# A change to a kernel

A Trainium2 kernel in Tile. Each change is traced through the code before it is run; then its result is given, and at the end why.

## The inputs

From the reference program:

~~~python
D_MODEL = 1024
BATCH = 1
SEQ = 512
DEPTH = 2
GRID_W = 64
CTX_LEN = 256
N_MIXERS = 2
N_CONV_LAYERS = (DEPTH + N_MIXERS - 1) // N_MIXERS
N_ATTN_LAYERS = DEPTH // N_MIXERS
HEAD_DIM = 128
N_HEADS = D_MODEL // HEAD_DIM
N_KV_HEADS = N_HEADS // 4
GQA_GROUP = N_HEADS // N_KV_HEADS
QKV_DIM = (N_HEADS + 2 * N_KV_HEADS) * HEAD_DIM
ROPE_THETA = 10000.0
ROPE_FREQS = HEAD_DIM // 4
Q_BLOCK = 128
D_FF = 2816
CONV_WIDTH = 3
N_SUBLAYERS = 3
N_MOD = 3
NORM_EPS = 1e-6
MACARON_WEIGHT = 0.5
kernel_name = "hybrid_conv_gqa_macaron_dit"
_drawn_inputs = setup_inputs
def setup_inputs(seed: int = 0) -> dict:
    key = jax.random.key(seed)
    ks = jax.random.split(key, 20)
    d, f = D_MODEL, D_FF
    nrm = jax.random.normal
    return {
        "x": nrm(ks[0], (BATCH, SEQ, d), jnp.float32),
        "c": nrm(ks[1], (BATCH, d), jnp.float32),
        "ctx": nrm(ks[2], (BATCH, CTX_LEN, d), jnp.float32),
        "c_ctx": nrm(ks[3], (d,), jnp.float32),
        "ada_w": nrm(ks[4], (DEPTH, d, N_SUBLAYERS * N_MOD * d), jnp.float32) * (0.5 * d ** -0.5),
        "ada_b": nrm(ks[5], (DEPTH, N_SUBLAYERS * N_MOD * d), jnp.float32) * 0.02,
        "norm_g": 1.0 + 0.02 * nrm(ks[6], (DEPTH, N_SUBLAYERS, d), jnp.float32),
        "final_g": 1.0 + 0.02 * nrm(ks[7], (d,), jnp.float32),
        "ffn_w_in": nrm(ks[8], (DEPTH, 2, d, 2 * f), jnp.float32) * d ** -0.5,
        "ffn_w_out": nrm(ks[9], (DEPTH, 2, f, d), jnp.float32) * f ** -0.5,
        "conv_w_in": nrm(ks[10], (N_CONV_LAYERS, d, 3 * d), jnp.float32) * d ** -0.5,
        "conv_w": nrm(ks[11], (N_CONV_LAYERS, CONV_WIDTH, d), jnp.float32) * CONV_WIDTH ** -0.5,
        "conv_w_out": nrm(ks[12], (N_CONV_LAYERS, d, d), jnp.float32) * d ** -0.5,
        "attn_w_qkv": nrm(ks[13], (N_ATTN_LAYERS, d, QKV_DIM), jnp.float32) * d ** -0.5,
        "attn_q_g": 1.0 + 0.02 * nrm(ks[14], (N_ATTN_LAYERS, HEAD_DIM), jnp.float32),
        "attn_k_g": 1.0 + 0.02 * nrm(ks[15], (N_ATTN_LAYERS, HEAD_DIM), jnp.float32),
        "attn_w_o": nrm(ks[16], (N_ATTN_LAYERS, N_HEADS * HEAD_DIM, d), jnp.float32) * (N_HEADS * HEAD_DIM) ** -0.5,
    }
def setup_inputs(seed=0):
    import zlib
    import numpy as np
    out = dict(_drawn_inputs(seed))
    spreads = {}
    factors = {'ctx': 5.278, 'norm_g': 4.064, 'final_g': 2.861, 'attn_q_g': 8.0, 'attn_k_g': 8.0}
    for name, (base, spread) in spreads.items():
        noise = np.random.default_rng([zlib.crc32(name.encode()), seed]).standard_normal(out[name].shape)
        drawn = base * np.exp(spread * noise) if base else spread * noise
        out[name] = __import__('jax').numpy.asarray(drawn.astype(out[name].dtype))
    for name, factor in factors.items():
        out[name] = (out[name] * factor).astype(out[name].dtype)
    return out
~~~

## The kernel

This version passes the check below. Parts that the changes do not touch are left out, as marked.

~~~python
import numpy as np
from contextlib import ExitStack, contextmanager
import concourse.bass as bass
import concourse.tile as tile
from concourse import mybir
from concourse._compat import with_exitstack
from concourse.masks import make_identity
F32 = mybir.dt.float32
F32R = mybir.dt.float32r
BF16 = mybir.dt.bfloat16
AF = mybir.ActivationFunctionType
ALU = mybir.AluOpType
AX = mybir.AxisListType
PSUM = bass.MemoryType.PSUM
P = 128
D = 1024
KC = D // P
F = 2816
FC = F // P
NL = 512
NX = 256
NT = NL + NX
NH = NT // 2
# ... lines 24 to 30 left out
FFN_PARTS = (2, 4, 4, 4, 4, 4)
LAST_PARTS = (3, 3, 4, 4, 4, 4)
FFN_DIRECT, CONV_DIRECT, BOOT_DIRECT, LAST_DIRECT = 2, 3, 3, 3
# ... lines 34 to 40 left out
BOTH = ((0, NL), (NL, NX))
HALVES = ((0, NL // 2), (NL // 2, NL // 2))
LAST = ((0, 384), (384, 128))
TOKENS = ((0, NH), (NH, NH))
# ... lines 45 to 51 left out
PRODUCTS = {"M1": ("A11", "B11", "A"), "M2": ("A12", "B21", "B"), "M3": ("S4", "B22", "C"), "M4": ("A22", "T4", "A"),
            "M5": ("S1", "T1", "C"), "M6": ("S2", "T2", "A"), "M7": ("S3", "T3", "A")}
T_SLOTS = {"B11": (0, 1), "B21": (2, 3), "B12": (4, 5), "T4": (4, 5), "T1": (6, 7), "B22": (8, 9), "T2": (10, 11), "T3": (12, 13)}
LAST_T_SLOTS = {**T_SLOTS, "T1": (12, 13), "T3": (6, 7)}
F_SLOTS = {(0, 0): 12, (1, 0): 13, (0, 1): 10, (1, 1): 11}
LAST_F_SLOTS = {**F_SLOTS, (0, 0): 6, (1, 0): 7}
# ... lines 58 to 60 left out
WARM = (26, 3, 6)
# ... lines 62 to 66 left out
def segments(off, n):
    out = []
    if off < NL:
        out.append((LAT, off, min(off + n, NL) - off))
    if off + n > NL:
        out.append((CTX, max(off, NL), off + n - max(off, NL)))
    return out
def product_order(count, parts, direct, boot=False):
    ends = {}
    at = 0
# ... lines 77 to 80 left out
    def done(c):
        if c in ends:
            order.append((ends[c], "out"))
# ... lines 84 to 93 left out
    for c in range(direct + 1, count):
        order += [(c, "M1"), (c, "M2"), (c - 1, "M7"), (c, "M5"), (c, "M6"), (c - 1, "M4")]
        if c == count - 1:
            order.append((c, "M7"))
        order.append((c - 1, "M3"))
        done(c - 1)
    order += [(count - 1, "M4"), (count - 1, "M3")]
    done(count - 1)
    return order
@with_exitstack
def backbone(ctx: ExitStack, tc: tile.TileContext, a: dict, out: bass.AP):
# ... lines 105 to 107 left out
    xp = ctx.enter_context(tc.tile_pool(name="xp", bufs=1))
    tmp = ctx.enter_context(tc.tile_pool(name="tmp", bufs=4))
    wp = ctx.enter_context(tc.tile_pool(name="wp", bufs=3))
# ... lines 111 to 121 left out
    def ptile(name, shape=(P, 512)):
        pool, tag = bank[name]
        return pool.tile(list(shape), F32, name=f"ps_{name}", tag=tag)
    packed = ctile("packed", [P, sum(n for _, n in VECTORS)])
    nc.sync.dma_start(packed, a["vectors"])
    vec, at = {}, 0
# ... lines 128 to 148 left out
    def slot(n, shape, name, dt=F32R):
        return xp.tile([P, *shape], dt, name=name, tag=f"T{n}")
# ... lines 151 to 156 left out
    def raw_add(src, shape, users):
        raws.append((src, shape, users))
# ... lines 159 to 163 left out
            t = wp.tile([P, D], F32, name=f"raw{n}", tag="raw", bufs=RAWS)[:, : u * k * P]
# ... lines 165 to 169 left out
    def raw_used(n):
        raw_tiles[n][1] -= 1
        if not raw_tiles[n][1]:
            raw_tiles.pop(n)
# ... lines 174 to 194 left out
    def w_fill(most=1 << 30):
        end = state["next"] + most
        while state["next"] < min(len(stream), end):
# ... lines 198 to 209 left out
            ready.append((where, dst))
# ... lines 211 to 215 left out
    def w_get(most=1 << 30):
# ... lines 217 to 220 left out
        taken.append(where)
# ... lines 222 to 230 left out
    def add_plain(raw, u, ks, where=None, event=None):
# ... lines 232 to 234 left out
        stream.append((event, where, ks.stop - ks.start, make))
# ... lines 236 to 241 left out
    def add_out(w, k0, npart, held=None, key="", events=(None, None), extra=None, event=None):
# ... lines 243 to 251 left out
    def add_products(key, sources, order, parts, direct, out_w, held, home=None):
        raw = {}
# ... lines 254 to 261 left out
        for c, m in order:
            if m == "first":
                for q in range(4):
                    for cc in range(direct):
                        stream.append((None, home(cc, q), 4, None))
# ... lines 267 to 282 left out
    def add_product(g, u, m):
# ... lines 284 to 308 left out
        stream.append((None, None, 4, make))
    ffn_order = {boot: product_order(FC, FFN_PARTS, BOOT_DIRECT if boot else FFN_DIRECT, boot) for boot in (False, True)}
    last_order = product_order(FC, LAST_PARTS, LAST_DIRECT)
# ... lines 312 to 315 left out
    def starts(parts):
        out = [0]
        for n in parts:
            out.append(out[-1] + n)
        return out
    def o_place(g, m):
        if g == 0:
            return None, "late" if m >= 4 else None
        if m < 4:
            return ("home", ("o", m)), "late"
# ... lines 326 to 328 left out
    def w_list():
        f0 = starts(LAST_PARTS)
# ... lines 331 to 337 left out
        ffn_products(0, 0, lambda c, q: ("home", ("late", 3 * q + c)) if 3 * q + c >= GRANULES else None)
# ... lines 339 to 354 left out
        add_products("f12", sources, last_order, LAST_PARTS, LAST_DIRECT, lambda p: (a["ffn_w_out"][3], f0[p], LAST_PARTS[p]), LAST_HELD)
# ... lines 356 to 360 left out
    def ada_setup(bp):
# ... lines 362 to 368 left out
        boot_tiles["sums"] = bp.tile([P, 4, 2], F32, name="ads", tag="ads")
# ... lines 370 to 376 left out
    def ada_direct(n, loaded):
        ps = ptile("B")
# ... lines 379 to 386 left out
        pt = ptile("S" if n == 4 else "B", (P, 4, P))
        for j in range(4):
            pe.transpose(pt[:, j, :], row[:, j * P : (j + 1) * P], boot_tiles["ident"])
        yield
        sums = boot_tiles["sums"]
        dve.tensor_reduce(out=sums, in_=pt.rearrange("p j (g c) -> p j c g", g=4)[:, :, :2, :], axis=AX.X, op=ALU.add)
        if n < 4:
            ks = slice(2 * n, 2 * n + 2)
            dve.tensor_tensor(out=mods[0][:, 0:2, ks, :], in0=sums.rearrange("p (m k) v -> p m k v", m=2), in1=ada_b[:, 0, 0:2, ks].unsqueeze(3).to_broadcast((P, 2, 2, 2)), op=ALU.add)
            dve.scalar_tensor_tensor(out=scl[:, ks, :], in0=mods[0][:, 1, ks, :], scalar=1.0, in1=norm_g[:, 0, 0, ks].unsqueeze(2).to_broadcast((P, 2, 2)), op0=ALU.add, op1=ALU.mult)
            if n == 3:
                ada_done.update((0, hm) for hm in range(4))
        else:
            ks = slice(4 * (n - 4), 4 * (n - 4) + 4)
            dve.tensor_tensor(out=mods[0][:, 2, ks, :], in0=sums, in1=ada_b[:, 0, 2, ks].unsqueeze(2).to_broadcast((P, 4, 2)), op=ALU.add)
# ... lines 402 to 404 left out
    def ada_next(n):
        if n < ahead["limit"]:
            i, m, k, c0 = ada_blocks[n]
            pool, tag = (tmp, "r") if ahead["key"] == "c01" else (ahead["pool"], "aw")
            w = ada_loaded[n] = pool.tile([P, HALF], F32, name=f"aw{i}_{m}_{k}_{c0}", tag=tag, bufs=ADA_DEPTH[ahead["key"]])
            nc.sync.dma_start(w, a["ada_t"][i, m, k, :, c0 : c0 + HALF])
    def ada_block(n, v, nv):
        while n not in ada_loaded:
            ada_next(ada_freed.pop(0))
# ... lines 414 to 419 left out
        if v == nv - 1:
            ada_loaded.pop(n)
            ada_freed.append(n + ADA_DEPTH[ahead["key"]])
            if k == KC - 1 and c0:
                ada_done.update({(i, 2 * m), (i, 2 * m + 1)})
# ... lines 425 to 433 left out
    def ada_list():
        vectors = [(i, m) for i in range(2) for m in range(9) if i or m > 2]
        t0 = 0
        for key, t1 in ADA_BY.items():
            first = len(ada_blocks)
            tasks = ada_tasks[key] = []
            for c0 in (0, HALF):
                if c0:
                    tasks += [lambda: rows_load(HALF)] + [rest] * 8 + [rows_silu] + [rest] * 3
                for i, m in vectors[t0:t1]:
                    nv = mod_groups(i, m)
                    for k in range(KC):
                        tasks += [lambda n=len(ada_blocks), v=v, nv=nv: ada_block(n, v, nv) for v in range(nv)]
                        ada_blocks.append((i, m, k, c0))
            ada_range[key] = first, len(ada_blocks)
            t0 = t1
    def bg_start(key, pool, slots):
        tasks = ada_tasks.pop(key, [])
        pace.update(tasks=tasks, steps=len(tasks), done=0, now=0, slots=slots, total=sum(slots.values()))
        if tasks:
            ahead.update(pool=pool, key=key, start=ada_range[key][0], limit=ada_range[key][1])
    def bg(at):
        while ada_freed:
            ada_next(ada_freed.pop(0))
# ... lines 458 to 466 left out
        pace["now"] += pace["slots"].get(at, 0)
        due = min(pace["steps"], -(-pace["steps"] * pace["now"] // pace["total"]))
# ... lines 469 to 492 left out
    def preload_ln_exp():
        tc.keep_in_program_order(act.preload_act_table_set(LN_EXP))
    def rsqrt(r, ps, rows, n, dim):
        y = tmp.tile([P, NL], F32, name="y", tag="t")[:rows, :n]
        act.activation(y, ps, AF.Ln, scale=1.0 / dim)
# ... lines 498 to 507 left out
    def rstd_of(th, tl, n, dim, r):
        ps = ptile("S")[:, :n]
        pe.matmul(ps, ones_r, th, start=True, stop=False)
        pe.matmul(ps, ones_r, tl, start=False, stop=True)
# ... lines 512 to 544 left out
    H_SLOTS = {"full": ((0, 1, 2, 3), (4, 5, 8, 9), 2, NT), "lat": ((0, 1, 2), (3, 6, 7), 3, NL)}
    def norm_steps(i, s, grp, rs, layout):
        off, n = grp
        his, los, per, width = H_SLOTS[layout]
        late = []
        def low():
            m, t = late.pop()
            shifted_low(hl[m][:, off : off + n], hh[m][:, off : off + n], i, s, grp, m, t)
        def step(m):
            if off == 0 and m % per == 0:
                h2 = slot(his[m // per], [per, width], f"h{m}")
                l2 = slot(los[m // per], [per, width], f"hl{m}")
                for q in range(min(per, KC - m)):
                    hh[m + q], hl[m + q] = h2[:, q, :], l2[:, q, :]
            t = scaled(grp, rs[0], m)
            shifted(hh[m][:, off : off + n], i, s, grp, m, t)
            if late:
                low()
            late.append((m, t))
            if m == KC - 1:
                low()
        return [lambda m=m: step(m) for m in range(KC)]
    lay = dict(n=NH, tokens=TOKENS, groups=BOTH, total=NT, T=T_SLOTS, F=F_SLOTS)
    T, full = {}, {}
    region = []
    def in_order():
        region.append(ExitStack())
        region[0].enter_context(tc.manual_schedule(engines=BOOT_ORDERED))
    def free_order():
        region.pop().close()
    def t_tiles(name):
        T[name] = [slot(n, [4, lay["n"]], f"t{name}{z}") for n, z in zip(lay["T"][name], "hl")]
    def t_split(name, src, ks):
        split(T[name][0][:, ks], T[name][1][:, ks], src[:, ks])
# ... lines 579 to 585 left out
    def opening(i, s):
        one, two = lay["tokens"]
# ... lines 588 to 590 left out
        def normed(half, tok, p):
            if p == 0:
                full[half, tok] = slot(lay["F"][half, tok], [4, lay["n"]], f"f{half}{tok}", F32)
            off, n = lay["tokens"][tok]
            m = 4 * half + PAIRS[p].start
            dve.tensor_tensor(out=full[half, tok][:, PAIRS[p]], in0=xs(slice(m, m + 2), off, n), in1=rs[lay["tokens"][tok]].unsqueeze(1).to_broadcast((P, 2, n)), op=ALU.mult)
        def modulated(half, tok, p, mode=None):
            off, n = lay["tokens"][tok]
            for k in range(PAIRS[p].start, PAIRS[p].stop):
                m = 4 * half + k
                for v, o, w in segments(off, n):
                    at = full[half, tok][:, k, o - off : o - off + w]
# ... lines 603 to 607 left out
        def parted(half, tok, p, which="both"):
# ... lines 609 to 611 left out
            hi, lo = T[name][0][:, PAIRS[p]], T[name][1][:, PAIRS[p]]
            src = full[half, tok][:, PAIRS[p]]
# ... lines 614 to 617 left out
        def entered(m, which):
            half, k = divmod(m, 4)
            at = full[half, 0][:, k]
            if k == 0 and which == "hi":
                t_tiles(f"B{half + 1}1")
            hi, lo = (t[:, k] for t in T[f"B{half + 1}1"])
# ... lines 624 to 628 left out
                act.activation(at, at, AF.Identity, scale=scale, bias=shift)
                act.activation(hi, at, AF.Copy)
            else:
                dve.tensor_tensor(out=lo, in0=at, in1=hi.bitcast(F32), op=ALU.subtract)
        def minus(o, x, y, p):
            dve.tensor_tensor(out=o[:, PAIRS[p]], in0=x[:, PAIRS[p]], in1=y[:, PAIRS[p]], op=ALU.subtract)
        def sums(which, p):
            if which == "T1":
                minus(full[0, 0], full[0, 1], full[0, 0], p)
            elif which == "T2":
# ... lines 639 to 649 stand in the diff
                t_tiles(which)
            t_split(which, full[which] if which in full else full[0, 0], PAIRS[p])
        def squares(tok, ms):
            for m in ms:
                sq_add(m, lay["tokens"][tok])
        def parts(tok):
            rs["parts", tok] = norm_parts(lay["tokens"][tok])
        def root(tok):
            rstd(lay["tokens"][tok], rs["parts", tok])
        def start():
            full.clear()
# ... lines 661 to 663 left out
        return dict(evict=evict, start=start, squares=squares, parts=parts, root=root, normed=normed, entered=entered, modulated=modulated, parted=parted, sums=sums, sum_parted=sum_parted)
    def mm3(ps, wh, wl, xh, xl, first, last, **kw):
        pe.matmul(ps, wh, xh, start=first, stop=False, **kw)
        pe.matmul(ps, wh, xl, start=False, stop=False, **kw)
        pe.matmul(ps, wl, xh, start=False, stop=last, **kw)
    def banks(grp, count, own=False):
        off, n = grp
        got = []
        tag = "A" if off == 0 else "B"
        if n > 256 or own:
            return [ptile(tag) for _ in range(count)]
        for c in range(0, count, 2):
            t = ptile(tag, (P, 2, 256))
# ... lines 677 to 686 stand in the diff
        off, n = grp
        up = list(zip(units, ps))
        order = [(k, q) for k in range(KC) for q in up] if interleave else [(k, q) for q in up for k in range(KC)]
        for q, (k, (unit, p)) in enumerate(order):
            hook = hooks.get(q, mid if 2 * q == len(order) else None)
            if hook:
                hook()
            wh, wl = unit[k // 4]
            mm3(p[:, :n], wh[:, k % 4, :], wl[:, k % 4, :], hh[k][:, off : off + n], hl[k][:, off : off + n], k == 0, k == KC - 1)
    def w_units(count):
        return [[w_get(), w_get()] for _ in range(count)]
    pending = []
    gates = []
    def settle():
        while pending:
            pending.pop(0)()
# ... lines 703 to 709 stand in the diff
                mm3(ps[u][:, :n], wh[:, f, :], wl[:, f, :], gh[f][:, off : off + n], gl[f][:, off : off + n], f == 0, f == npart - 1)
            if gates:
                gates.pop()()
            for m, p in zip(ms, ps):
                for v, o, w in segments(off, n):
                    x = xs(m, o, w)
                    dve.scalar_tensor_tensor(out=x, in0=p[:, o - off : o - off + w], scalar=gat[:, m, v : v + 1], in1=x, op0=ALU.mult, op1=ALU.add)
        held = []
        major = width == 3
        for m0 in range(0, KC, width):
            ms = range(m0, min(m0 + width, KC))
            units = [w_get() for _ in ms]
            if after:
                run(passes[0], ms, units, major)
                held.append((ms, units))
                for m in ms:
                    sq_add(m, passes[0])
                if m0 < KC // 2 <= m0 + width:
                    preload_ln_exp()
# ... lines 729 to 731 left out
            else:
                for grp in groups:
                    run(grp, ms, units, major)
                    major = False
                    yield
                w_done()
            major = False
        if after:
            in_order()
            steps = iter(after(passes[0], norm_parts(passes[0])))
# ... lines 742 to 744 left out
            for j in range(0, KC, n2):
                ms, units = zip(*flat[j : j + n2])
                run(passes[1], ms, units, False)
                for what, n in behind.get(j, ()):
                    if what == "norm":
                        for _ in range(n):
                            for step in [next(steps, None)]:
                                if step:
                                    step()
# ... lines 754 to 756 left out
            for step in steps:
                step()
            w_done()
            held_tiles.clear()
            pending.extend(after(passes[1], norm_parts(passes[1])))
# ... lines 762 to 765 left out
    def out_close(gh, gl, npart, op):
        one, two = lay["tokens"]
        def run(grp, ms, units, major=False):
            off, n = grp
            ps = out_banks(grp, len(ms))
            todo = [(f, u) for f in range(npart) for u in range(len(ms))] if major else [(f, u) for u in range(len(ms)) for f in range(npart)]
            for f, u in todo:
                wh, wl = units[u]
                mm3(ps[u][:, :n], wh[:, f, :], wl[:, f, :], gh[f][:, off : off + n], gl[f][:, off : off + n], f == 0, f == npart - 1)
            for m, p in zip(ms, ps):
                for v, o, w in segments(off, n):
                    x = xs(m, o, w)
                    dve.scalar_tensor_tensor(out=x, in0=p[:, o - off : o - off + w], scalar=gat[:, m, v : v + 1], in1=x, op0=ALU.mult, op1=ALU.add)
        in_order()
        held = []
        for m0 in range(0, KC, 3):
            ms = range(m0, min(m0 + 3, KC))
            units = [w_get(2) for _ in ms]
            run(one, ms, units, m0 == 0)
            held += zip(ms, units)
            op["squares"](0, ms)
            if m0 == 3:
                preload_ln_exp()
# ... lines 789 to 795 left out
        for m, unit in held:
            run(two, [m], [unit])
            for name, *args in behind.get(m, ()):
# ... lines 799 to 801 left out
    def attention_close(old, new, units, op):
        one, two = lay["tokens"]
# ... lines 804 to 810 left out
        for m in range(KC):
            fresh.append(w_get(0))
            add_heads(one, m, [(fresh[m], new)], out_banks(one, 1)[0])
# ... lines 814 to 818 left out
        for m in range(KC):
            unit, where = units[m]
            add_heads(two, m, [(unit, old), (fresh[m], new)], out_banks(two, 1)[0])
            taken.extend(where)
            w_done()
            for name, *args in behind.get(m, ()):
# ... lines 825 to 827 left out
    def add_heads(grp, m, sources, ps):
        off, n = grp
        todo = [(*unit, oh[f], ol[f], f) for unit, (oh, ol) in sources for f in range(4)]
        for q, (wh, wl, xh, xl, f) in enumerate(todo):
            mm3(ps[:, :n], wh[:, f, :], wl[:, f, :], xh[:, off : off + n], xl[:, off : off + n], q == 0, q == len(todo) - 1)
        if gates:
            gates.pop()()
        x = xs(m, off, n)
        dve.scalar_tensor_tensor(out=x, in0=ps[:, :n], scalar=gat[:, m, 0:1], in1=x, op0=ALU.mult, op1=ALU.add)
    OPENING = {(0, 0): [("squares", 1, [7])], (0, 2): [("parts", 1)], (2, 0): [("root", 1)],
               (2, 1): [("normed", 0, 1, 0), ("modulated", 0, 1, 0, "short"), ("parted", 0, 1, 0, "hi"), ("normed", 0, 1, 1)],
               (2, 2): [("modulated", 0, 1, 1, "short"), ("parted", 0, 1, 0, "lo"), ("parted", 0, 1, 1, "hi"), ("normed", 1, 1, 0)],
               (2, 3): [("modulated", 1, 1, 0, "short"), ("parted", 0, 1, 1, "lo"), ("parted", 1, 1, 0, "hi"), ("normed", 1, 1, 1)],
               (3, 0): [("modulated", 1, 1, 1, "short"), ("parted", 1, 1, 0, "lo"), ("parted", 1, 1, 1, "hi")],
# ... lines 842 to 848 stand in the diff
                    op[name](*args)
            return go
# ... lines 851 to 858 stand in the diff
        return hooks
    def out_phase(*args):
        for _ in out_steps(*args):
            pass
    def gated(gp, count, width, per, tags):
        got = []
        for z in "hl":
            chunks = []
            for f in range(0, count, per):
                t = gp.tile([P, per, width], F32R, name=f"g{z}{f}", tag=tags(z, f // per))
                chunks += [t[:, q, :] for q in range(per)]
            got.append(chunks)
        return got
    behind_outs = []
    def products(gp, key, order, parts, direct, chunk, straight, out_args, after, passes, hooks, hold):
        live = {}
        boot = hooks.get("boot")
        at = starts(parts)
        total = at[-1]
        pairs = [0]
        begin, end = 10 if key == "c01" else 12, 7 * (total - 2 - direct) - 1
        slots, count = {}, 0
        for c, m in order:
            if m == "out":
                if begin <= count <= end:
                    slots.update({(count, 1 + q): OUT_WEIGHT[q % 2] for q in range(6)})
            elif c >= direct:
                count += 1
                if begin <= count <= end:
                    slots[count, 0] = 1
        bg_start(key, stage["aw"], slots)
        traced_products = 0
        def first_half():
            grains = [[] for _ in range(direct)]
            for q in range(4):
                for c in range(direct):
                    grains[c].append(w_get(0))
            mark = taken[:]
            taken.clear()
            banks_of = [[ptile(t, (P, NH)) for t in "AC"] for _ in range(direct)]
# ... lines 899 to 904 left out
            def run_k(m, c):
                kh, k = divmod(m, 4)
                xh, xl = T[f"B{kh + 1}1"]
# ... lines 908 to 914 left out
            for c in range(direct):
                evictions.append(lambda c=c: straight(c, 0, banks_of[c]))
        def directly(n, c, m):
# ... lines 918 to 921 left out
            if kh not in st["taken"]:
                mark = len(taken)
                st[kh] = [w_get(0) for _ in range(2)]
                st["taken"][kh] = taken[mark:]
                del taken[mark:]
            if kh == 0:
                st["ps", half] = [ptile(t, (P, lay["n"])) for t in ("BS" if pairs[0] == (0 if boot else 3) else "AC")]
                pairs[0] += 1
            xh, xl = T[f"B{kh + 1}{half + 1}"]
            for k in range(4):
                for (wh, wl), ps in zip(st[kh], st["ps", half]):
                    mm3(ps, wh[:, k, :], wl[:, k, :], xh[:, k, :], xl[:, k, :], kh == 0 and k == 0, kh == 1 and k == 3)
                if (n, k) in hooks:
                    hooks[n, k]()
                if k == 2 and half:
                    w_fill(1)
            st["used"][kh] = st["used"].get(kh, 0) + 1
# ... lines 939 to 941 left out
            if kh == 1:
                evictions.append(lambda ps=st["ps", half]: straight(c, half, ps))
                if n not in hold:
                    evict()
        def product(c, m):
            st = live.setdefault(c, {})
            _, tname, tag = PRODUCTS[m]
            first = m in ("M1", "M2", "M5")
            if first:
                st[tag] = ptile(tag, (P, lay["n"]))
            ps = st[tag]
            wh, wl = w_get()
            th, tl = T[tname]
# ... lines 955 to 957 left out
            if c == total - 1:
                traced.add((key, m))
            if m == "M1":
                st["g1"] = qp.tile([P, lay["n"]], F32, name="g1", tag="g1", bufs=2)
# ... lines 962 to 964 left out
            elif m == "M5":
                st["c22"] = qp.tile([P, lay["n"]], F32, name="c22", tag="c22", bufs=2)
                act.activation(st["c22"], ps, AF.Copy)
            elif m == "M6":
                st["g2"] = qp.tile([P, lay["n"]], F32, name="g2", tag="g2", bufs=2)
# ... lines 970 to 976 left out
            else:
                dve.tensor_tensor(out=st["g2"], in0=ps, in1=st["g2"], op=ALU.add)
                chunk(c, "c12", st)
                live.pop(c)
        steps = [n for n, (c, m) in enumerate(order) if m != "out" and c < direct]
        for n, (c, m) in enumerate(order):
            if m == "out":
                last = c == len(parts) - 1
                if last and after == "final":
                    out_last(*out_args(c), gp)
                elif last and isinstance(after, dict):
                    out_close(*out_args(c), after)
                else:
                    steps_of = out_steps(lay["groups"], passes, *out_args(c), after if last else None, out_banks, 3)
                    for q, _ in enumerate(steps_of):
                        bg((traced_products, 1 + q))
                    if n in hooks:
                        hooks[n]()
# ... lines 995 to 1003 left out
            if n in hooks and m != "out":
                hooks[n]()
            if n == steps[-1]:
                free_order()
    def ffn(gp, i, s, after, passes, hooks, parts=FFN_PARTS, order=ffn_order[False], direct=FFN_DIRECT, hold=(1, 3)):
        st_g = {}
        at = starts(parts)
        part = {f: p for p in range(len(parts)) for f in range(at[p], at[p + 1])}
        key = f"f{i}{s}"
        def g_of(f):
            p = part[f]
            if p not in st_g:
                st_g[p] = gated(gp, parts[p], lay["total"], 2, lambda z, q: f"G{'hl'.index(z) * 2 + q}")
            return [x[f - at[p]] for x in st_g[p]]
        def chunk(f, what, st):
            if what == "c11":
                act.activation(st["g1"], st["g1"], AF.Silu)
            elif what == "c21":
# ... lines 1022 to 1024 left out
                split(gh[:, : lay["n"]], gl[:, : lay["n"]], g1)
            elif what == "c12":
# ... lines 1027 to 1032 left out
                split(gh[:, lay["n"] :], gl[:, lay["n"] :], g2)
        def straight(f, half, ps):
            if f == half == 0:
                gates.append(lambda: gate_vec(i, s, True))
            off, n = lay["tokens"][half]
            t = qp.tile([P, lay["n"]], F32, name="gd", tag="c22" if f == 2 else f"g{1 + half}", bufs=2)
# ... lines 1039 to 1049 left out
            else:
                behind_outs.append(lambda: list(parts_of_g()))
        def out_args(p):
            gh, gl = st_g.pop(p)
            return gh, gl, parts[p]
        products(gp, key, order, parts, direct, chunk, straight, out_args, after, passes, hooks, hold)
    def conv(gp, i, s, after, passes, hooks):
        st_z, us = {}, {}
        def z_of(j):
            p = j // 4
            if p not in st_z:
                st_z[p] = gated(gp, 4, NT, 2, lambda z, q: f"G{'hl'.index(z) * 2 + q}")
# ... lines 1062 to 1101 left out
        def straight(c, half, ps):
# ... lines 1103 to 1111 left out
            else:
                if half == 0:
                    gates.append(lambda: gate_vec(i, s, False))
                for j in range(2):
                    gate_out(j, half, ps[j])
        def out_args(p):
            zh, zl = st_z.pop(p)
            return zh, zl, 4
        with tc.tile_pool(name="conv", bufs=1) as cp:
            products(gp, "c01", conv_order, (6, 6), CONV_DIRECT, chunk, straight, out_args, after, passes, hooks, (1, 3))
    def attention(gp, i, s, after):
        isq = HD ** -0.5
        kh, kl = ([gp.tile([P, NT], F32R, name=f"k{z}{g}", tag=f"k{z}{g}") for g in range(KVH)] for z in "hl")
        vh, vl = ([gp.tile([P, 6, HD], F32R, name=f"v{z}{g}", tag=f"v{z}{g}") for g in range(KVH)] for z in "hl")
        rq = gp.tile([P, 4, HEADS], F32, name="rq", tag="rq")
        nrq = gp.tile([P, 4, HEADS], F32, name="nrq", tag="nrq")
        qf = []
        ident = gp.tile([P, P], F32, name="ident", tag="ident")
        make_identity(nc, ident)
        for u in range(2):
            homes["o", u] = lambda n, u=u: gp.tile([P, 2, D // 2], F32R, name=n, tag=f"wo{u}")
        for u, tags in ((2, ("kh0", "kl0")), (3, ("vh0", "vl0")), (4, ("th", "tl"))):
            homes["o", u] = lambda n, tags=tags: [gp.tile([P, D // 2], F32R, name=f"{n}{t}", tag=t) for t in tags]
        part_tiles[:] = (gp, "th"), (gp, "tl")
        with psum(B=2, S=1, Q=1), ExitStack() as core:
# ... lines 1137 to 1141 left out
            pq = ptile("Q")
# ... lines 1143 to 1166 left out
            def q_head(p, h):
                if h % 2 == 0:
                    pair = gp.tile([P, 2, NL], F32, name=f"qs{h}", tag=f"wo{h // 2 % 2}")
# ... lines 1170 to 1177 left out
                        pe.matmul(pq[32 * g : 32 * g + 32, :], pick[:, 1 - row : 33 - row], squares[4 * row + g], start=(row == 0), stop=(row == 1), tile_position=(0, 32 * g), skip_group_check=True)
                return post
            lat, cxt = BOTH
            heads = []
            def behind(n):
                work = {}
                def step(j):
                    if j:
                        work["post"]()
                    if j < n:
# ... lines 1188 to 1194 stand in the diff
                if not qf:
                    for q in range(0, HEADS, 3):
                        t = slot((6, 7, 10)[q // 3], [3, NL], f"qf{q}", F32)
                        qf.extend(t[:, c, :] for c in range(min(3, HEADS - q)))
                project(lat, unit, [p], hooks=behind(n))
                w_done()
                heads.append(lambda: q_head(p, h))
            def k_project(grp, n):
                ps = banks(grp, 2, own=(grp is lat))
                project(grp, wk, ps, interleave=(grp is lat), hooks=behind(n))
# ... lines 1205 to 1220 left out
            wv = [w_get() for _ in range(4)]
            def value_chunk(sc, count=0):
                post = heads.pop(0)() if count else None
                p = ptile("B", (P, 2, 256))[:, 0, :]
                ts = slice(sc * P, (sc + 1) * P)
                for k in range(KC):
                    if post and k == KC // 2:
                        post()
                        post = heads.pop(0)() if count > 1 else None
# ... lines 1230 to 1242 left out
            sums = tmp.tile([P, NL], F32, name="r8", tag="r", bufs=2)
            act.activation(sums, pq, AF.Copy)
            value_chunk(2)
            pt = ptile("S", (P, 4, P))
            for b in range(4):
                pe.transpose(pt[:, b, :], sums[:, b * P : (b + 1) * P], ident)
            each = tmp.tile([P, 4, HEADS], F32, name="each", tag="each", bufs=1)
            dve.tensor_scalar_add(each.rearrange("p b (c g) -> p b c g", g=4), pt.rearrange("p b (g c) -> p b c g", g=4)[:, :, :2, :], EPS * HD)
# ... lines 1251 to 1255 left out
            def o_tiles(g):
                got = []
                for n in ((4, 5, 8), (11, 12, 13))[g]:
                    t = slot(n, [3, NL], f"o{n}")
                    got += [t[:, c, :] for c in range(3)]
                return got[:4], got[4:8]
            early.close()
            bank["T"], bank["O"] = bank["B"], bank["Q"]
            cp = core.enter_context(tc.tile_pool(name="core", bufs=2))
            core.enter_context(psum(C=2))
            gates.append(lambda: gate_vec(i, s, False))
            st = {"turns": 0}
            def scores(h, blk):
                g = h // 4
                if blk == 0:
                    qh = tmp.tile([P, NL], F32R, name="qh", tag="r", bufs=2)
                    ql = gp.tile([P, NL], F32R, name="ql", tag=("th", "tl")[h % 2])
# ... lines 1273 to 1276 left out
                sc = ptile("C", (P, 1024))[:, :NT]
# ... lines 1278 to 1286 left out
                act.activation(pr, sc, AF.Exp, bias=sm[:, 1:2], scale=rq[:, blk, h : h + 1], accum_out=sm[:, 2:3])
                dve.reciprocal(sm[:, 3:4], sm[:, 2:3])
                if blk % 2:
                    act.activation(pr, pr, AF.Copy, scale=sm[:, 3:4])
                else:
                    dve.tensor_scalar_mul(pr, pr, sm[:, 3:4])
                return pr
            def turn(h, blk, pr):
                half, qq = divmod(blk, 2)
                if qq == 0:
                    st["p"] = [slot(2 * half + z, [6, 2 * P], f"p{z}") for z in range(2)]
# ... lines 1298 to 1304 stand in the diff
                    split(ph[:, *at], pl[:, *at], pt)
                return ph, pl
            def values(h, half, ph, pl):
                g = h // 4
                if half == 0:
                    st["po"] = ptile("O", (P, 2, 2 * P))
                    if h % 4 == 0:
                        st["o", g] = o_tiles(g)
                p = st["po"][:, half, :]
                oh, ol = st["o", g]
                for c in range(6):
# ... lines 1316 to 1321 left out
            def add_first(m):
                mark = len(taken)
                unit = w_get(0)
                units.append((unit, taken[mark:]))
                del taken[mark:]
                add_heads(HALVES[0], m, [(unit, st["o", 0])], ptile("A"))
# ... lines 1328 to 1330 left out
            ready.append(scores(*blocks[1]))
# ... lines 1332 to 1334 left out
            for n, (h, blk) in enumerate(blocks):
                if n + 2 < len(blocks):
                    ready.append(scores(*blocks[n + 2]))
                if n == 4:
                    traced.add("late")
                if n == 27:
                    traced.add("turned")
                if n == 16:
                    bank["A"] = bank["S"]
                if n in FILLS:
                    w_fill(1)
                p = turn(h, blk, ready[n])
                ready[n] = None
                next(work, None)
                if blk % 2:
                    work = values(h, blk // 2, *p)
                    if n > 16:
                        add_first((n - 17) // 2)
            for _ in work:
# ... lines 1354 to 1360 stand in the diff
        one, two = LAST
        held, roots = [], {}
        ones = gp.tile([P, P], F32, name="ones", tag="ones")
        eps = gp.tile([P, two[1]], F32, name="epsw", tag="epsw")
        dve.memset(ones, 1.0)
        dve.memset(eps, EPS * D / P)
        def run(grp, ms, units):
            off, n = grp
            if n > 256:
                ps = out_banks(grp, len(ms))
            else:
                pair = out_banks(grp, 1)[0].rearrange("p (u n) -> p u n", u=2)
                ps = [pair[:, u] for u in range(len(ms))]
            for (wh, wl), p in zip(units, ps):
                for f in range(npart):
                    mm3(p[:, :n], wh[:, f, :], wl[:, f, :], gh[f][:, off : off + n], gl[f][:, off : off + n], f == 0, f == npart - 1)
            for m, p in zip(ms, ps):
                x = xs(m, off, n)
                dve.scalar_tensor_tensor(out=x, in0=p[:, :n], scalar=gat[:, m, 0:1], in1=x, op0=ALU.mult, op1=ALU.add)
# ... lines 1380 to 1383 left out
        def scaled(grp, m, count, queue):
            off, n = grp
            x = x_all[:, m : m + count, off : off + n]
            dve.tensor_tensor(out=x, in0=x, in1=roots[grp].unsqueeze(1).to_broadcast((P, count, n)), op=ALU.mult)
            queue.dma_start(out[m : m + count, :, off : off + n].rearrange("m p n -> p m n"), x)
        for m0 in range(0, KC, 2):
            ms = range(m0, m0 + 2)
            units = [w_get() for _ in ms]
            held.append((ms, units))
            run(one, ms, units)
# ... lines 1394 to 1396 left out
            if m0 == 2:
                preload_ln_exp()
        in_order()
        parts = norm_parts(one)
        sums = ptile("S")[:, : two[1]]
        squares = {}
        def add_squares(ms):
            for m in ms:
                pe.matmul(sums, ones, squares[m], start=(m == 0), stop=False)
        for ms, units in held:
            run(two, ms, units)
            if ms[0] == 2:
                root = ptile("A")[:, : one[1]]
# ... lines 1410 to 1415 left out
            for m in ms:
                squares[m] = gp.tile([P, two[1]], F32, name="sq", tag="sq", bufs=4)
# ... lines 1418 to 1422 left out
        pe.matmul(sums, ones, eps, start=False, stop=True)
# ... lines 1424 to 1427 left out
        rsqrt(roots[two], sums, P, two[1], D)
# ... lines 1429 to 1433 left out
    def then(i, s, layout):
        def go(grp, parts):
# ... lines 1436 to 1440 left out
            return [lambda: rs.append(norm_rstd(grp, *parts))] + norm_steps(i, s, grp, rs, layout)
        return go
    with tc.tile_pool(name="apool", bufs=1) as apool, tc.tile_pool(name="g0", bufs=1) as gp, tc.tile_pool(name="qp", bufs=1) as qp, psum(A=3, B=1, C=3, S=1):
# ... lines 1444 to 1448 left out
        def run(steps, n=1):
            for _ in range(n):
                next(steps, None)
        @contextmanager
        def aw_pool():
            with tc.tile_pool(name="aw", bufs=1) as stage["aw"]:
                yield
        with tc.tile_pool(name="boot", bufs=1) as bp:
# ... lines 1457 to 1459 left out
            for n, make in ((8, lambda n: gp.tile([P, 2, D // 2], F32R, name=n, tag="G1")), (9, lambda n: gp.tile([P, 2, D // 2], F32R, name=n, tag="G3")),
                            (10, lambda n: slot(6, [2, D // 2], n)), (11, lambda n: slot(7, [2, D // 2], n))):
                homes["late", n] = make
            def three(n):
                return slot(n, [3, NL], f"ada{n}", F32)
            def three_g(q):
                return gp.tile([P, 3, NL], F32, name=f"adg{q}", tag=f"G{q}")
            def by_raws(n):
                return [(wp.tile([P, 2, NL], F32, name=f"adraw{n}", tag="raw", bufs=RAWS), k, k + 2) for k in range(0, KC, 2)]
# ... lines 1469 to 1471 left out
            pieces = []
            def piece(tiles):
                n = len(pieces)
                pieces.append(ada_direct(n, ada_load(n, tiles)))
# ... lines 1476 to 1493 left out
            for n in range(4 * BOOT_DIRECT):
                _, where, k, _ = stream[n]
                units.append(place(n, where, k))
                ready.append((where, units[n]))
                state["next"] += 1
                state["open"] += where is None
            def warm(n):
                idle = ptile("A", (P, 3, P))
                for _ in range(n):
                    pe.matmul(idle, ones_r, ones_r.unsqueeze(1).to_broadcast((P, 3, P)), start=True, stop=True)
            def parts_of_w(q, c):
# ... lines 1505 to 1518 stand in the diff
            run(pieces[0], 2)
            warm(WARM[2])
            def first_steps(run_k):
                def enter(m):
                    return [("entered", m, "hi"), ("entered", m, "lo")]
                behind = {0: [("w", 0, 0), *enter(0), ("w", 0, 1)], 1: [("w", 0, 2), *enter(1)], 2: [("normed", 0, 0, 1), ("w", 1, 0)], 3: [("vector", 1, 3), ("w", 1, 1)], 4: [("vector", 1, 1), ("w", 1, 2)],
                          5: [("vector", 1, 1), *enter(2)], 6: [("squares", 1, range(2))], 7: [*enter(3), ("normed", 1, 0, 0)], 8: [("w", 2, 0)],
                          9: [("vector", 2, 3), ("squares", 1, range(2, 4))], 10: [("vector", 2, 1), ("w", 2, 1)], 11: [("vector", 2, 1), *enter(4), ("squares", 1, range(4, 6))], 12: [("w", 2, 2), ("squares", 1, range(6, 8))],
                          13: [*enter(5), ("parts", 1)], 14: [("normed", 1, 0, 1)],
                          15: [("root", 1), ("vector", 3, 3), ("w", 3, 0)], 16: [("vector", 3, 1), ("w", 3, 1)], 17: [("vector", 3, 1), *enter(6)],
# ... lines 1529 to 1532 left out
                for n in range(KC * BOOT_DIRECT):
                    do(*behind.get(n, ()))()
                    run_k(*divmod(n, BOOT_DIRECT))
            def do(*items):
                def go():
                    for name, *args in items:
                        own[name](*args) if name in own else op[name](*args)
                return go
            own = {"vector": lambda n, m: run(pieces[n], m), "w": parts_of_w}
            hooks = {"boot": first_steps, (1, 1): do(("evict",)), (1, 3): do(("sums", "T1", 0)), (2, 0): do(("sums", "T1", 1)),
                     (3, 2): do(("vector", 5, 1)), (3, 3): do(("vector", 5, 2)), (4, 1): do(("vector", 5, 2)), (5, 1): do(("sums", "T3", 0), ("sums", "T3", 1)),
                     6: do(("sum_parted", "T1", 0), ("sum_parted", "T1", 1), ("sums", "T2", 0), ("sums", "T2", 1)),
                     7: do(("sum_parted", "T2", 0), ("sum_parted", "T2", 1)),
                     9: do(("sums", "T4", 0), ("sums", "T4", 1), ("sum_parted", "T3", 0), ("sum_parted", "T3", 1), ("sum_parted", "T4", 0), ("sum_parted", "T4", 1))}
            op1 = opening(0, 1)
            with aw_pool():
                ffn(gp, 0, 0, op1, TOKENS, hooks, order=ffn_order[True], direct=BOOT_DIRECT, hold=(0,))
        op2 = opening(0, 2)
        with aw_pool():
            conv(gp, 0, 1, op2, TOKENS, opening_hooks(op1, 12))
        op3 = opening(1, 0)
        with aw_pool():
            ffn(gp, 0, 2, op3, TOKENS, opening_hooks(op2, 8))
        with aw_pool():
            ffn(gp, 1, 0, then(1, 1, "full"), BOTH, opening_hooks(op3, 8))
        assert not ada_tasks
    with tc.tile_pool(name="sums", bufs=1) as sp, ExitStack() as stage["banks"]:
        stage["ssq"] = lambda: sp.tile([P, NT], F32, name="ssq", tag="ssq")
        op4 = opening(1, 2)
# ... lines 1562 to 1568 stand in the diff
    col = (t % GRID_W).astype(np.float32)
    inv = (np.float32(ROPE_THETA) ** (-np.arange(NF, dtype=np.float32) / np.float32(NF))).astype(np.float32)
    c = np.empty((P, NL), np.float32)
    s = np.empty((P, NL), np.float32)
    for ax, pos in enumerate((row, col)):
        ang = inv[:, None] * pos[None, :]
        for half in range(2):
            sl = slice(64 * half + 32 * ax, 64 * half + 32 * ax + 32)
            c[sl] = np.cos(ang)
            s[sl] = np.sin(ang) if half else -np.sin(ang)
    return c, s
def _layout(i):
# ... lines 1581 to 1585 left out
    xt = np.concatenate([arr("x")[0], arr("ctx")[0]], axis=0).T
    o["x"] = xt.reshape(KC, P, NT)
    o["cvec"] = np.stack([vec(arr("c")[0]).T, vec(arr("c_ctx")).T], axis=-1)
# ... lines 1589 to 1596 left out
    o["final_g"] = vec(arr("final_g")).T
# ... lines 1598 to 1613 left out
    o["vectors"] = np.concatenate([o.pop(n).reshape(P, -1) for n, _ in VECTORS], axis=1)
    return {k: np.ascontiguousarray(v, dtype=np.float32) for k, v in o.items()}
def kernel(**inputs):
# ... lines 1617 to 1628 left out
    got = r.results[0]["out_0"]
    return np.ascontiguousarray(got.reshape(D, NL).T)[None]
~~~

## The check

Each version is built for the chip and then run in the instruction-level simulator with its race detector on. The run must end, and the outputs must be finite and agree with the reference within bounds. A version can fail by a data race, a semaphore race, a deadlock, NaN or inf, wrong values, a read of memory that it has not written, or a refusal by the build. The simulator fills memory that was never written with NaN and refuses most reads of bytes that still belong to an earlier tile. Tile gives a tile its slot at its first write; tiles of one tag take their slots in the order in which the code first writes them, while other ready work may be reordered; a deadlock over slots is found when the kernel is built. The race detector takes semaphore waits and drains, with what follows from them, as order. Queue order serves between TensorE's matmuls and transposes, except in the row-tile case below; on another engine it does not order a compute instruction's write after an earlier compute instruction's read, whatever the distance. It also counts as data races, when nothing orders them, two engines on one PSUM bank and 32-partition quadrant, reads included; two matmuls from different row tiles of one tiling mode into one bank and quadrant; and two Pool instructions in which different Q7 cores both read or both write the same 16 partitions, the cores being counted from each operand's start partition. A wait on an engine's compute instruction covers its earlier compute instructions. Most reads of SBUF or PSUM bytes last written under another tensor's name are refused, padding included.

## Change 1, to the kernel above

~~~diff
--- before.py
+++ after.py
@@ -639,11 +639,11 @@
                 minus(full[0, 0], full[1, 1], full[0, 0], p)
             elif which == "T3":
                 if p == 0:
-                    full["T3"] = gp.tile([P, 4, lay["n"]], F32, name="fT3", tag="G1")
+                    full["T3"] = gp.tile([P, 4, lay["n"]], F32, name="fT3", tag=lay.get("T3", "G1"))
                 minus(full["T3"], full[1, 1], full[0, 1], p)
             else:
                 if p == 0:
-                    full["T4"] = gp.tile([P, 4, lay["n"]], F32, name="fT4", tag="G3")
+                    full["T4"] = gp.tile([P, 4, lay["n"]], F32, name="fT4", tag=lay.get("T4", "G3"))
                 minus(full["T4"], full[1, 0], full[0, 0], p)
         def sum_parted(which, p):
             if p == 0:
@@ -677,10 +677,10 @@
             got += [t[:, 0, :], t[:, 1, :]][: count - c]
         return got
     out_turn = [0]
-    def out_banks(grp, count):
+    def out_banks(grp, count, opens=False):
         got = []
-        for _ in range(count):
-            got.append(ptile("CA"[out_turn[0] % 2]))
+        for n in range(count):
+            got.append(ptile("CAA"[n] if opens else "CA"[out_turn[0] % 2]))
             out_turn[0] += 1
         return got
     def project(grp, units, ps, interleave=False, mid=None, hooks={}):
@@ -703,7 +703,7 @@
     def out_steps(groups, passes, gh, gl, npart, after, alloc, width):
         def run(grp, ms, units, major):
             off, n = grp
-            ps = alloc(grp, len(ms))
+            ps = alloc(grp, len(ms), major and not after)
             todo = [(f, u) for f in range(npart) for u in range(len(ms))] if major else [(f, u) for u in range(len(ms)) for f in range(npart)]
             for f, u in todo:
                 wh, wl = units[u]
@@ -842,7 +842,7 @@
                (3, 1): [("parted", 1, 1, 1, "lo")], (4, 1): [("evict",)], (4, 2): [("sums", "T1", 0)], (4, 3): [("sums", "T1", 1)], (5, 0): [("sum_parted", "T1", 0)],
                (5, 1): [("sum_parted", "T1", 1)], (5, 3): [("sums", "T2", 0)], (6, 0): [("sums", "T2", 1)], (6, 2): [("sums", "T3", 0), ("sums", "T3", 1)]}
     LAST_MOVED = {(2, 0): (1, 0), (2, 1): (1, 1), (2, 2): (1, 2), (2, 3): (1, 3), (3, 0): (2, 0), (3, 1): (2, 1)}
-    def opening_hooks(op, count, moved={}):
+    def opening_hooks(op, count, moved={}, late=False):
         def do(items):
             def go():
                 for name, *args in items:
@@ -851,8 +851,14 @@
         hooks = {moved.get(at, at): do(items) for at, items in OPENING.items()}
         if count > 8:
             hooks[7, 0], hooks[7, 2] = do([("sum_parted", "T2", 0)]), do([("sum_parted", "T2", 1)])
-            hooks[8, 0] = do([("sums", "T4", 0), ("sums", "T4", 1), ("sum_parted", "T3", 0), ("sum_parted", "T3", 1)])
-            hooks[9, 1] = do([("sum_parted", "T4", 0), ("sum_parted", "T4", 1)])
+            if late:
+                hooks.pop((6, 2))
+                hooks[8, 1], hooks[9, 1], hooks[10, 1], hooks[11, 1] = (do([item]) for item in (("sums", "T3", 0), ("sums", "T3", 1), ("sum_parted", "T3", 0), ("sum_parted", "T3", 1)))
+                hooks[12] = do([("sums", "T4", 0), ("sums", "T4", 1)])
+                hooks[13] = do([("sum_parted", "T4", 0), ("sum_parted", "T4", 1)])
+            else:
+                hooks[8, 0] = do([("sums", "T4", 0), ("sums", "T4", 1), ("sum_parted", "T3", 0), ("sum_parted", "T3", 1)])
+                hooks[9, 1] = do([("sum_parted", "T4", 0), ("sum_parted", "T4", 1)])
         else:
             hooks[8] = do([("sum_parted", "T2", 0), ("sum_parted", "T2", 1)])
             hooks[10] = do([("sums", "T4", 0), ("sums", "T4", 1), ("sum_parted", "T3", 0), ("sum_parted", "T3", 1), ("sum_parted", "T4", 0), ("sum_parted", "T4", 1)])
@@ -1188,7 +1194,7 @@
                         work["post"] = heads.pop(0)()
                 if n:
                     step(0)
-                return {3 * j + 2 * (n == 1): lambda j=j: step(j) for j in range(1, n + 1)}
+                return {3 * j + 4 * (n == 1): lambda j=j: step(j) for j in range(1, n + 1)}
             def q_project(h, n, tag="A"):
                 p = ptile(tag)
                 unit = w_units(1)
@@ -1298,7 +1304,7 @@
                 ph, pl = st["p"]
                 for c0 in (0, 3):
                     st["turns"] += 1
-                    pt = ptile("T" if h >= 4 or st["turns"] % 3 else "S", (P, 4, P))[:, :3, :]
+                    pt = ptile("T" if h >= 4 or st["turns"] % 3 != 2 else "S", (P, 4, P))[:, :3, :]
                     for c in range(3):
                         pe.transpose(pt[:, c, :], pr[:, (c0 + c) * P : (c0 + c + 1) * P], ident)
                     at = slice(c0, c0 + 3), slice(qq * P, (qq + 1) * P)
@@ -1354,7 +1360,7 @@
                 pass
             traced.add("heads")
         part_tiles[:] = (tmp, "t"), (tmp, "t")
-        lay.update(n=NL // 2, tokens=HALVES, groups=((0, NL),), total=NL, T=LAST_T_SLOTS, F=LAST_F_SLOTS)
+        lay.update(n=NL // 2, tokens=HALVES, groups=((0, NL),), total=NL, T=LAST_T_SLOTS, F=LAST_F_SLOTS, T3="fT3", T4="fT4")
         stage["banks"].enter_context(psum(A=3, B=1, C=3, S=1))
         attention_close(st["o", 0], st["o", 1], units, after)
     def out_last(gh, gl, npart, gp):
@@ -1505,14 +1511,12 @@
                 hi, lo = units[BOOT_DIRECT * q + c]
                 split(hi, lo, pairs[q][:, 2 * c : 2 * c + 2, :].rearrange("p u (k c) -> p (u k) c", c=P))
             warm(WARM[0])
+            preload_ln_exp()
             op["squares"](0, range(KC))
-            preload_ln_exp()
             op["parts"](0)
             op["root"](0)
             warm(WARM[1])
-            run(pieces[0], 1)
-            warm(WARM[1])
-            run(pieces[0], 1)
+            run(pieces[0], 2)
             warm(WARM[1])
             run(pieces[0], 1)
             op["normed"](0, 0, 0)
@@ -1562,7 +1566,7 @@
         with tc.tile_pool(name="g1", bufs=1) as gp:
             attention(gp, 1, 1, op4)
         with tc.tile_pool(name="g2", bufs=1) as gp, tc.tile_pool(name="q2", bufs=1) as qp, tc.tile_pool(name="aw2", bufs=1) as stage["aw"]:
-            ffn(gp, 1, 2, "final", None, opening_hooks(op4, 12, LAST_MOVED), LAST_PARTS, last_order, LAST_DIRECT)
+            ffn(gp, 1, 2, "final", None, opening_hooks(op4, 12, LAST_MOVED, True), LAST_PARTS, last_order, LAST_DIRECT)
 def _rope_tables():
     t = np.arange(NL)
     row = (t // GRID_W).astype(np.float32)
~~~

### Trace

1. The hunks, in the diff's order.
 - `sums`, T3 and T4: the tags become `lay.get("T3", "G1")` and `lay.get("T4", "G3")`, in pool `gp`.
 - `out_banks`: new argument `opens`; the PSUM tags are "C","A","A" when it is set.
 - `out_steps.run`: passes `major and not after` as a third argument to `alloc`.
 - `opening_hooks`: new `late`; T3 and T4 work moves to later hooks.
 - `behind` in attention: step position `3*j + 4*(n==1)`.
 - `turn`: which third turn uses tag "S" instead of "T".
 - `lay.update`: adds `T3="fT3"`, `T4="fT4"`.
 - Boot: `preload_ln_exp()` goes before the squares; one `warm` and one split of `run(pieces[0], …)` are merged.
 - Last ffn call: passes `late=True`.

2. `alloc(grp, len(ms), major and not after)`. The printed call is `out_steps(lay["groups"], passes, *out_args(c), after if last else None, out_banks, 3)`, whose `alloc` is `out_banks`, now taking three arguments. Could another caller pass `banks(grp, count, own=False)`? It also takes a third positional. Both signatures accept it. `out_close`, `attention_close` and `out_last` call `out_banks(grp, n)`, and the default serves them.

3. "CAA"[n] with `count` at most 3 (width 3): n = 0, 1, 2, inside the string. The first trip has `major = width == 3` True, then `major = False` after the first group. In that group the tags are C, A, A where the alternation gave CAC or ACA. The pool is `psum(A=3, B=1, C=3, S=1)`, 8 banks in all. Can the two A tiles wait for a tile whose reader comes later in program order? A deadlock needs a tile still live with its release behind the new write. Live product tiles at an "out" step matter: `done(c-1)` comes after (c, M1), (c, M2), (c-1, M7), (c, M5), (c, M6), (c-1, M4), (c-1, M3). Tags: M1 A, M2 B, M5 C are the first writers; M6 and M7 reuse `st["A"]`, and M4 too by its tag. So each chunk holds one A, one B, one C. At an "out", chunk c has A and C live, and chunk c-1 has ended with M3, the last read of which is in `chunk`'s predecessor line. That leaves 2 A and 2 C banks beside the live ones: C, A, A takes one C and two A. Their earlier occupants have been evicted by instructions already traced. No cycle; it only waits.

4. That count must also hold for the last "out", when no chunk is live, and for the direct chunks. `order` puts "out" at `done(c)` points; direct chunks use "AC" or "BS" pairs whose eviction may be deferred by `hold` (1, 3) or (0,). Held evictions are closures in `evictions`. An "out" for part 0 needs the chunks of that part complete: FFN_PARTS[0] = 2 with FFN_DIRECT 2, so an out could follow the direct chunks. `product_order`'s direct lines are left out; but `hooks` contain "evict" at (1,1) or (4,1), before any chunk product reaches its `done`, and a part's g must be written before its out. Held tiles are then gone.

5. `late` hooks. The call's count is 12, so the `count > 8` branch runs. `hooks.pop((6, 2))`: OPENING has the key (6, 2), and LAST_MOVED does not rename it, so the pop finds it. Keys become (8,1), (9,1), (10,1), (11,1), 12, 13. Do these fire? In `directly`, `(n, k) in hooks` is tested with n the index into `order` and k 0..3, for direct steps. With LAST_DIRECT 3 the direct steps number 3 chunks × 2 halves × 2 kh = 12, indices 0..11 if none is interleaved with products; old keys (9,1) and count 12 agree with that. So (8,1) to (11,1) are direct steps, and 12 and 13 are the next two entries, fired by `if n in hooks and m != "out"`. For an out entry the hook fires inside that branch instead. Each fires once.

6. Order of users: `sums` T3 p=0 allocates, p=1 finishes; `sum_parted` T3 0 and 1 follow; then T4 both; then its parting. T3 reads full[1,1] and full[0,1]; T4 reads full[1,0] and full[0,0]. Did T1 or T2 overwrite full[0,0]? T1 writes `full[0,0] = full[0,1] - full[0,0]`, T2 `full[1,1] - full[0,0]`, so full[0,0] then is B22-T1, that is T2; and T4 = full[1,0] - full[0,0]. T3 does not touch full[0,0], so moving it before or after leaves values alike. T2's parting at (7,0), (7,2) reads full[0,0], still ahead of nothing that overwrites it.

7. Slots: LAST_F_SLOTS are (0,0): 6, (1,0): 7, (0,1): 10, (1,1): 11. LAST_T_SLOTS: T1 (12,13), T3 (6,7), T2 (10,11), T4 (4,5). This is the decisive place: parting T2 writes slots 10 and 11, the homes of full[0,1] and full[1,1]. Before the diff, T3's sums ran at (6,2), ahead of T2's parting at (7,0), so full[0,1] and full[1,1] had had their last read. Now `sum_parted T2 0` at (7,0) runs `t_tiles("T2")`, which makes tiles of tags T10 and T11, and `t_split` writes them. The old holders of T10 and T11 are full[0,1] and full[1,1], allocated by `slot(lay["F"][half, tok], …)`.

8. Their last readers: `minus(full["T3"], full[1, 1], full[0, 1], p)` for p=0 at (8,1) and p=1 at (9,1), both traced after (7,0). A tile's slot is released only after all its accessors. So the T2 write needs the release, which needs the subtraction at (9,1). Can the subtraction run first? The boundary is `in_order()`, which enters `tc.manual_schedule(engines=BOOT_ORDERED)`, and `products` calls `free_order()` only at `n == steps[-1]`, so a region is open through the direct steps. The list BOOT_ORDERED is left out. Where it covers the engine of the T3 subtraction (DVE, `dve.tensor_tensor`) and of the split, the subtraction stands behind the split, which waits for it: a cycle. Even with ACT doing part of the split, the `lo` half is a subtraction of the kind `entered` gives to DVE.

9. The same order comes again: `sum_parted T3` at (10,1) writes T6 and T7, held by full[0,0] and full[1,0], whose last reader is `sums T4` at 12. The older order put `sums T4` before `sum_parted T3` in one hook. If step 11 closes the region, T4 at 12 lies outside it while the T3 parting is inside, which gives a second wait on later work.

10. Remaining places. fT3 and fT4 tags are each 4 × 256 × 4 = 4096 bytes a partition in `g2`, 8192 in all; the total of that stage cannot be formed from the printed lines. The tiles are written before they are parted. `behind`: for n=1 the key is 3+4 = 7, against 3+2 = 5 before; `project` with non-interleaved order has q = 0..7 for one unit, so key 7 fires. For larger n the keys are unchanged.

11. `turn`: `turns % 3 != 2` still picks S once in three, on turns 2, 5, 8 rather than 3, 6, 9. S has one bank; each such tile is read by the split in the same turn, so it is freed in order. Boot: `preload_ln_exp` moves ahead of the squares; the table set serves Ln and Exp, and a later activation of another function is not altered in value by it on the lines printed. `run(pieces[0], 2)` advances the generator as two single runs did; only warm matmuls go.

12. Weighing. The one place that does not close is steps 7 to 9: tags T10 and T11 are asked for by the T2 tiles before the last reads of the tiles that hold them, inside an ordered region, and T6 and T7 may repeat it. Tile's releases would not let stale data through, so the expected form is a wait on slots that cannot end, found at the build. The remaining doubt is whether BOOT_ORDERED holds DVE. The forecast is a deadlock.

Verdict before the run: it deadlocks (chance of passing: 6 in 100).

### Result

The version deadlocked.

~~~text
DeadlockException: Deadlock detected!
Tile raw259_20625 (needed by I-20626, InstDMACopy from kernel.py::167) is waiting for a slot of tag 'raw' of pool 'wp' (bufs=5); all of that tag's slots are held by raw254_19930, raw255_20157, raw256_20198, raw257_20301, raw258_20332.
Tile tT2h_20604 (needed by I-20606, InstActivation from kernel.py::152) is waiting for a slot of tag 'T10' of pool 'xp' (bufs=1); all of that tag's slots are held by f01_20399.
If the tiles on a line above must be live at the same time, raise bufs= for their tag or give some of them another tag.
  line 1630, in kernel: with _tile.TileContext(nc) as tc, tc.manual_schedule(engines=ORDERED):
~~~

## Trying a fix

Step 7, with step 8's release order, found it: `tT2h` wants tag T10, held by `f01`, which is full[0,1] and which the later T3 subtraction reads. The `raw259` wait likely follows behind it. Step 9's T6 and T7 place, T3 parted before T4's sums, gets the same reordering.

~~~diff
--- before.py
+++ after.py
@@ -851,11 +851,11 @@
         hooks = {moved.get(at, at): do(items) for at, items in OPENING.items()}
         if count > 8:
-            hooks[7, 0], hooks[7, 2] = do([("sum_parted", "T2", 0)]), do([("sum_parted", "T2", 1)])
             if late:
                 hooks.pop((6, 2))
-                hooks[8, 1], hooks[9, 1], hooks[10, 1], hooks[11, 1] = (do([item]) for item in (("sums", "T3", 0), ("sums", "T3", 1), ("sum_parted", "T3", 0), ("sum_parted", "T3", 1)))
+                hooks[8, 1], hooks[9, 1], hooks[10, 1], hooks[11, 1] = (do([item]) for item in (("sums", "T3", 0), ("sums", "T3", 1), ("sum_parted", "T2", 0), ("sum_parted", "T2", 1)))
                 hooks[12] = do([("sums", "T4", 0), ("sums", "T4", 1)])
-                hooks[13] = do([("sum_parted", "T4", 0), ("sum_parted", "T4", 1)])
+                hooks[13] = do([("sum_parted", "T3", 0), ("sum_parted", "T3", 1), ("sum_parted", "T4", 0), ("sum_parted", "T4", 1)])
             else:
+                hooks[7, 0], hooks[7, 2] = do([("sum_parted", "T2", 0)]), do([("sum_parted", "T2", 1)])
                 hooks[8, 0] = do([("sums", "T4", 0), ("sums", "T4", 1), ("sum_parted", "T3", 0), ("sum_parted", "T3", 1)])
                 hooks[9, 1] = do([("sum_parted", "T4", 0), ("sum_parted", "T4", 1)])
~~~

T2 is parted after both T3 subtractions, and T3 after both T4 subtractions, so each slot's last reader precedes its next writer. The eight-step branch parts T2 at 8 and T3 and T4 at 10; shifted by four, these are 12 and 14, so 11 and 13 should precede M6, M7 and M4. Risks are the left-out order, the 8192 bytes of fT3 and fT4, and a hidden second wait. Chance of passing: 80 in 100.

The patched version passed the check.

The pass confirms that the slot wait is gone and that the new hooks come early enough; the patched version was not run on a chip. The patch cures the fault. It keeps the late T3 subtractions but gives up the early T2 parting and the separate steps for T3's parting, now in hook 13. That M6, M7 and M4 come later was judged before the run by shifting the keys of the eight-step branch, since the order's direct lines are left out. The T3 reordering was not tested alone.

## Why change 1 failed

A tag with one slot passes to its next tile only after its holder's last access, and an ordered stream cannot bring a later read forward. The first half comes from the code's tags and the message; that the engines concerned are ordered is likely, since the lists are not printed. Before the change, the hook at `(6, 2)` did both T3 subtractions ahead of T2's parting at `(7, 0)`.

On a chip. The build stops while the instructions are being ordered, so no program exists and nothing reaches a chip.

The trace in hindsight. The forecast of a deadlock was right, by the true cause. Steps 7 and 8 decided it and hold: T2's tags against the T3 reads at (8,1) and (9,1). The message names T10 only; T11 is not named.

Steps 4 and 5 rested on left-out direct lines of `product_order`, and step 8 on the left-out `BOOT_ORDERED`. The message prints an outer `manual_schedule(engines=ORDERED)`, but not which list bound.

Step 9's second place, T6 and T7 asked for by T3's parting before the T4 sums, is not in the message, and no run tested it alone. The patched version no longer has that order: T4's sums stand at 12 and T3's parting at 13.

To carry over. When a change moves hooks in an ordered stream over tags with one slot, list for each tag the holder's last access and the next tile's first write, and check that the access still comes first. With more slots the same holds between a tile and the one whose slot it takes.
